# A change to a kernel

A Trainium2 kernel in Tile for eight cores. Each change is traced through the code before it is run; then its result is given, and at the end why.

## The inputs

From the reference program:

~~~python
D_MODEL = 1024
BATCH = 1
SEQ = 1024
DEPTH = 2
HEAD_DIM = 64
N_GROUPS = 4
GROUP_WIDTH = D_MODEL // N_GROUPS
N_GROUP_HEADS = GROUP_WIDTH // HEAD_DIM
N_IN_SLICES = 13
D_IN = N_IN_SLICES * GROUP_WIDTH
D_FF = 4 * D_MODEL
CONV_WIDTH = 4
RG_LRU_C = 8.0
RET_CHUNK = 128
HGRN_CHUNK = 64
SB_BLOCK = 128
ROPE_BASE = 10000.0
LN_EPS = 1e-5
NORM_EPS = 1e-6
GATE_FLOOR = 1e-30
DEEPNORM_ALPHA = (2 * DEPTH) ** 0.25
DEEPNORM_BETA = (8 * DEPTH) ** -0.25
kernel_name = "hybrid_rglru_retention_stickbreak_hgrn2"
_drawn_inputs = setup_float32
def setup_float32(seed: int = 0) -> dict:
    key = jax.random.key(0)
    ks = jax.random.split(key, 24)
    f32 = jnp.float32
    nrm = lambda k, shape, s: jax.random.normal(k, shape, f32) * s
    lam_u = jax.random.uniform(ks[10], (DEPTH, GROUP_WIDTH), f32, minval=0.9, maxval=0.999)
    lam_p = lam_u ** (1.0 / RG_LRU_C)
    return {
        "x": jax.random.normal(ks[0], (BATCH, SEQ, D_MODEL), f32),
        "ln_in_g": 1.0 + nrm(ks[1], (D_MODEL,), 0.02),
        "ln_in_b": nrm(ks[2], (D_MODEL,), 0.02),
        "w_in": nrm(ks[3], (DEPTH, D_MODEL, D_IN), D_MODEL ** -0.5),
        "conv_w": nrm(ks[4], (DEPTH, CONV_WIDTH, GROUP_WIDTH), CONV_WIDTH ** -0.5),
        "conv_b": nrm(ks[5], (DEPTH, GROUP_WIDTH), 0.02),
        "rg_wa": nrm(ks[6], (DEPTH, N_GROUP_HEADS, HEAD_DIM, HEAD_DIM), HEAD_DIM ** -0.5),
        "rg_ba": nrm(ks[7], (DEPTH, N_GROUP_HEADS, HEAD_DIM), 0.1),
        "rg_wx": nrm(ks[8], (DEPTH, N_GROUP_HEADS, HEAD_DIM, HEAD_DIM), HEAD_DIM ** -0.5),
        "rg_bx": nrm(ks[9], (DEPTH, N_GROUP_HEADS, HEAD_DIM), 0.1),
        "rg_lambda": jnp.log(lam_p) - jnp.log1p(-lam_p),
        "ret_norm_g": 1.0 + nrm(ks[11], (DEPTH, GROUP_WIDTH), 0.02),
        "hgrn_lb_logits": nrm(ks[12], (DEPTH, GROUP_WIDTH), 0.5),
        "hgrn_norm_g": 1.0 + nrm(ks[13], (DEPTH, GROUP_WIDTH), 0.02),
        "w_out": nrm(ks[14], (DEPTH, D_MODEL, D_MODEL), D_MODEL ** -0.5 * DEEPNORM_BETA),
        "ln1_g": 1.0 + nrm(ks[15], (DEPTH, D_MODEL), 0.02),
        "ln1_b": nrm(ks[16], (DEPTH, D_MODEL), 0.02),
        "w_up": nrm(ks[17], (DEPTH, D_MODEL, D_FF), D_MODEL ** -0.5),
        "w_down": nrm(ks[18], (DEPTH, D_FF, D_MODEL), D_FF ** -0.5 * DEEPNORM_BETA),
        "ln2_g": 1.0 + nrm(ks[19], (DEPTH, D_MODEL), 0.02),
        "ln2_b": nrm(ks[20], (DEPTH, D_MODEL), 0.02),
    }
def setup_float32(seed=0):
    import zlib
    import numpy as np
    out = dict(_drawn_inputs(seed))
    spreads = {}
    factors = {'conv_b': 3.026, 'rg_ba': 8.0, 'rg_bx': 8.0, 'ret_norm_g': 8.0, 'hgrn_norm_g': 8.0}
    for name, (base, spread) in spreads.items():
        noise = np.random.default_rng([zlib.crc32(name.encode()), seed]).standard_normal(out[name].shape)
        drawn = base * np.exp(spread * noise) if base else spread * noise
        out[name] = __import__('jax').numpy.asarray(drawn.astype(out[name].dtype))
    for name, factor in factors.items():
        out[name] = (out[name] * factor).astype(out[name].dtype)
    return out
def setup_inputs():
    return {k: jnp.asarray(v).astype(jnp.bfloat16) for k, v in setup_float32(0).items()}
~~~

## The kernel

This version passes the check below. Parts that the changes do not touch are left out, as marked.

~~~python
import math
import ml_dtypes
import numpy as np
import concourse.bass as bass
from concourse import mybir
BF = mybir.dt.bfloat16
F32 = mybir.dt.float32
AF = mybir.ActivationFunctionType
OP = mybir.AluOpType
GROUPS = [list(range(8))]
ALPHA = 4.0 ** 0.25
NEG = -1e30
AX, AG_, RQ, RK, RV, RG, SQ, SK, SV, DQ, DF, DV, DG = range(13)
def input_shard_spec():
    return {"x": (None, ("core_a", "core_b", "hbm"), None)}
def _constants():
    i = np.arange(128)
    ident = np.eye(128)
    tri = -(i[:, None] >= i[None, :]).astype(np.float64)
    negones = -np.ones((128, 128))
    same = (i[:, None] // 64 == i[None, :] // 64).astype(np.float64)
    avg = same / 64.0
# ... lines 23 to 30 left out
    for lv in range(7):
# ... lines 32 to 38 left out
    cb = np.concatenate([ident, tri, negones, avg, center, perm] + masks + [trimask], axis=1)
# ... lines 40 to 43 left out
    qdec = np.exp(lg[head][:, :, None] * (i[None, None, :] + 1.0))
    kdec = np.exp(lg[None, :] * (127.0 - i[:, None]))
    cf = np.concatenate([ident, dec.reshape(128, 512), qdec.reshape(128, 256), kdec], axis=1)
    inv = 10000.0 ** (-np.arange(0, 64, 2) / 64.0)
    pc = np.zeros((8, 128, 256 + 32 + 16 + 8))
# ... lines 49 to 56 left out
        pc[r] = np.concatenate(
            [
                np.cos(ang),
                np.sin(ang),
                np.broadcast_to(np.repeat(m, 4), (128, 32)),
                wret.reshape(128, 16),
# ... lines 63 to 72 left out
NSLOT = 22
DEPTH_DMA = 3
def kernel(tc, ins, outs):
    nc = tc.nc
    V, S, T, P = nc.vector, nc.scalar, nc.tensor, nc.gpsimd
    cb_np, cf_np, pc_np = _constants()
    cb_d = nc.inline_tensor(cb_np, name="cb_tab")
# ... lines 80 to 83 left out
    pid_v = nc.vector.partition_id()
    from contextlib import ExitStack
    with ExitStack() as st:
        cp = st.enter_context(tc.sbuf_pool(name="const", bufs=1))
        wp = st.enter_context(tc.sbuf_pool(name="weights", bufs=1))
        ap = st.enter_context(tc.sbuf_pool(name="acts", bufs=1))
        sp = st.enter_context(tc.sbuf_pool(name="small", bufs=2))
        pp = st.enter_context(tc.psum_pool(name="psum", bufs=4))
        def bank(dt=F32, n=512):
            return pp.tile([128, n], dt, tag="ps", name="ps")
        def bank2():
            return pp.tile([128, 2, 512], F32, tag="pb", name="pb", bufs=2)
        def t2(name, dt=BF, n=256):
            return ap.tile([128, n], dt, tag=name, name=name)
        j2 = lambda t_: t_.rearrange("p (j t) -> p j t", j=2)
        win_order = [AX, SK, SV, DF, DQ, DV, SQ, RK, RV, RQ, AG_, RG, DG]
        cb = cp.tile([128, 15 * 128], BF, name="cb")
        pc = cp.tile([128, 312], F32, name="pc")
        cf = cp.tile([128, 900], F32, name="cf")
        rows = {}
        def src_of(l, kind, i):
            if kind == "in":
                return ins["w_in"][l, :, 256 * i : 256 * i + 256].rearrange("(k p) c -> p k c", p=128)
            if kind == "up":
                return ins["w_up"][l, :, 256 * i : 256 * i + 256].rearrange("(k p) c -> p k c", p=128)
            w = ins["w_out" if kind == "out" else "w_down"]
            return w[l, 256 * i : 256 * i + 256, :].rearrange("(k p) c -> p k c", p=128)
        stream = []
        for l in range(2):
            for q, s_ in enumerate(win_order):
                stream.append((l, "in", s_))
                if l == 0 and q == 2:
                    stream.append((0, "const", "cb"))
                    stream.append((0, "const", "pc"))
                if l == 0 and q == 6:
                    stream.append((0, "const", "cf"))
            if l == 0:
                stream += [(0, "row", "ln_in_g"), (0, "row", "ln_in_b")]
            stream += [(l, "out", i) for i in range(4)]
            stream += [(l, "row", "ln1_g"), (l, "row", "ln1_b")]
            stream += [(l, "up", i) for i in range(16)]
            stream += [(l, "down", i) for i in range(16)]
            stream += [(l, "row", "ln2_g"), (l, "row", "ln2_b")]
        units, dmas = {}, []
        state = {"next": 0, "live": 0}
        def pump():
            while state["next"] < len(stream):
                l, kind, i = stream[state["next"]]
                if kind in ("in", "up", "out", "down"):
                    if state["live"] >= NSLOT:
                        return
                    state["live"] += 1
                    shape = [128, 8, 256] if kind in ("in", "up") else [128, 2, 1024]
                    t_ = wp.tile(shape, BF, name="w", tag="w", bufs=NSLOT)
                    units[l, kind, i] = t_
                    d = nc.sync.dma_start(out=t_[:], in_=src_of(l, kind, i))
                elif kind == "row":
                    t_ = cp.tile([128, 1024], BF, name=i + str(l), tag="lnv" + i[-1], bufs=2)
                    rows[i, l] = t_
                    src = ins[i][None, :] if i.startswith("ln_in") else ins[i][l : l + 1, :]
                    d = nc.sync.dma_start(out=t_[:], in_=src.broadcast_to([128, 1024]))
                elif i == "cb":
                    d = nc.sync.dma_start(out=cb[:, 128:], in_=cb_d[:, 128:])
                elif i == "pc":
                    d = nc.sync.dma_start(out=pc[:], in_=pc_d[bass.ds(pid_s * 128, 128), :])
                else:
                    d = nc.sync.dma_start(out=cf[:], in_=cf_d[:, :])
                if len(dmas) >= DEPTH_DMA:
                    tc.add_manual_dep(
                        d.ins,
                        dmas[-DEPTH_DMA].ins.name,
                        mybir.DependencyInfo(mybir.DependencyClass.Sync, mybir.DependencyReason.DATA),
                        reason="bounded weight prefetch",
                    )
                dmas.append(d)
                state["next"] += 1
        def done_unit():
            state["live"] -= 1
            pump()
        xt = ap.tile([128, 1024], BF, name="xt", tag="xt")
        nc.sync.dma_start(out=xt[:], in_=x[0, :, :])
        nc.scalar.dma_start(out=cb[:, 0:128], in_=cb_d[:, 0:128])
        lnrow = cp.tile([80, 128], BF, name="lnrow")
        for q, nm in enumerate(("ln_in_g", "ln_in_b")):
            nc.scalar.dma_start(out=lnrow[8 * q : 8 * q + 8, :], in_=ins[nm][:].rearrange("(k p) -> k p", p=128))
        prow = cp.tile([44, 128], BF, name="prow")
        nc.scalar.dma_start(out=prow[0:16, :], in_=ins["conv_w"][:, :, :].rearrange("l t (j p) -> (l t j) p", p=128))
        nc.scalar.dma_start(out=prow[16:20, :], in_=ins["conv_b"][:, :].rearrange("l (j p) -> (l j) p", p=128))
        nc.scalar.dma_start(out=prow[20:24, :], in_=ins["rg_ba"][:, :, :].rearrange("l (j u) i -> (l j) (u i)", u=2))
        nc.scalar.dma_start(out=prow[24:28, :], in_=ins["rg_bx"][:, :, :].rearrange("l (j u) i -> (l j) (u i)", u=2))
        nc.scalar.dma_start(out=prow[28:32, :], in_=ins["rg_lambda"][:, :].rearrange("l (j p) -> (l j) p", p=128))
        nc.scalar.dma_start(out=prow[32:36, :], in_=ins["ret_norm_g"][:, :].rearrange("l (j p) -> (l j) p", p=128))
        nc.scalar.dma_start(out=prow[36:40, :], in_=ins["hgrn_lb_logits"][:, :].rearrange("l (j p) -> (l j) p", p=128))
        nc.scalar.dma_start(out=prow[40:44, :], in_=ins["hgrn_norm_g"][:, :].rearrange("l (j p) -> (l j) p", p=128))
        for q, nm in enumerate(("ln1_g", "ln1_b", "ln2_g", "ln2_b")):
            nc.scalar.dma_start(
                out=lnrow[16 + 16 * q : 32 + 16 * q, :], in_=ins[nm][:, :].rearrange("l (k p) -> (l k) p", p=128)
            )
        gw = {}
        for nm in ("rg_wa", "rg_wx"):
            t_ = cp.tile([128, 2, 2, 128], BF, name=nm)
            P.memset(t_[:], 0.0)
            for u in range(2):
                nc.scalar.dma_start(
                    out=t_[64 * u : 64 * u + 64, :, :, 64 * u : 64 * u + 64],
                    in_=ins[nm][:, :, :, :].rearrange("l (j u) i o -> u i l j o", u=2)[u],
                )
            gw[nm] = t_
        pump()
        ident = cb[:, 0:128]
# ... lines 194 to 198 left out
        hmask = [cb[:, 768 + 128 * k : 896 + 128 * k] for k in range(8)]
        trimask = cb[:, 1792:1920]
        cosT, sinT = pc[:, 0:128], pc[:, 128:256]
# ... lines 202 to 206 left out
        qdec = cf[:, 640:896].rearrange("p (j t) -> p j t", j=2)
        kdec = cf[:, 896:900]
        mhalf = cp.tile([128, 4], F32, name="mhalf")
        V.memset(mhalf[:], -0.5)
        zeros = cp.tile([128, 128], F32, name="zeros")
        V.memset(zeros[:], 0.0)
        zrow = cp.tile([1, 256], BF, name="zrow")
        V.memset(zrow[:], 0.0)
        sst = cp.tile([128, 2, 2, 128], BF, name="sst")
        P.memset(sst[:], 0.0)
        lncol = cp.tile([128, 80], F32, name="lncol")
        par = cp.tile([128, 44], F32, name="par")
        pcol = lambda base, l, j: par[:, base + 2 * l + j : base + 2 * l + j + 1]
        def lncols(nm, l, k):
            if nm == "ln_in":
                return lncol[:, k : k + 1], lncol[:, 8 + k : 9 + k]
            b_ = 16 if nm == "ln1" else 48
            return lncol[:, b_ + 8 * l + k : b_ + 8 * l + k + 1], lncol[:, b_ + 16 + 8 * l + k : b_ + 17 + 8 * l + k]
        def ln_stats(src):
            stt = sp.tile([128, 2, 6], F32, tag="bn", name="bn")
            for c in range(2):
                V.bn_stats(stt[:, c, :], src[:, 512 * c : 512 * c + 512])
            mv = sp.tile([128, 2], F32, tag="mv", name="mv")
            V.bn_aggr(mv[:], stt[:].rearrange("p a b -> p (a b)"))
            rs = sp.tile([128, 1], F32, tag="rs", name="rs")
            V.tensor_scalar_add(rs[:], mv[:, 1:2], 1e-5)
            P.tensor_tensor(rs[:], rs[:], mhalf[:, 0:1], OP.pow)
            return mv[:, 0:1], rs[:]
        def layer_norm(src, nm, l):
            mean, rs = ln_stats(src)
            n = ap.tile([128, 1024], BF, tag="ln_n", name="ln_n")
            hT = ap.tile([128, 8, 128], BF, tag="hT", name="hT")
            tp = bank(BF, 1024)
            for c in range(2):
                cs = slice(512 * c, 512 * c + 512)
                V.tensor_scalar(n[:, cs], src[:, cs], mean, rs, OP.subtract, OP.mult)
                for k in range(4 * c, 4 * c + 4):
                    T.transpose(tp[:, 128 * k : 128 * k + 128], n[:, 128 * k : 128 * k + 128], ident)
            for k in range(8):
                g_, b_ = lncols(nm, l, k)
                if k in (1, 3, 6):
                    S.activation(hT[:, k, :], tp[:, 128 * k : 128 * k + 128], AF.Identity, scale=g_, bias=b_)
                else:
                    V.tensor_scalar(hT[:, k, :], tp[:, 128 * k : 128 * k + 128], g_, b_, OP.mult, OP.add)
            def residual():
                g, b = rows[nm + "_g", l], rows[nm + "_b", l]
                h = ap.tile([128, 1024], F32, tag="hres", name="hres")
                for c in range(2):
                    cs = slice(512 * c, 512 * c + 512)
                    P.tensor_scalar(h[:, cs], src[:, cs], mean, rs, OP.subtract, OP.mult)
                    P.tensor_tensor(h[:, cs], h[:, cs], g[:, cs], OP.mult)
                    P.tensor_tensor(h[:, cs], h[:, cs], b[:, cs], OP.add)
                return h
            return hT, residual
        def rstd_cols(o2):
            vps = bank()
            for j in range(2):
                T.matmul(
                    vps[:, 2 * j : 2 * j + 2], lhsT=o2[:, 128 * j : 128 * j + 128], rhs=avg[:, 0:128:64],
                    start=True, stop=True,
                )
            v4 = sp.tile([128, 4], F32, tag="v4", name="v4")
            V.tensor_scalar_add(v4[:], vps[:, 0:4], 1e-6)
            P.tensor_tensor(v4[:], v4[:], mhalf[:], OP.pow)
            r4 = t2("rst", F32)
            V.tensor_copy(
                r4[:].rearrange("p (h e) -> p h e", h=4), v4[:].unsqueeze(2).to_broadcast([128, 4, 64])
            )
            rps = bank()
            for j in range(2):
                T.transpose(rps[:, 128 * j : 128 * j + 128], r4[:, 128 * j : 128 * j + 128], identf)
            return rps
        lastmm = {}
        def mixers(l, hT, residual):
            def proj_ch(s_):
                ps = bank()
                w = units[l, "in", s_]
                for j in range(2):
                    for k in range(8):
                        lastmm[s_] = T.matmul(
                            ps[:, 128 * j : 128 * j + 128],
                            lhsT=w[:, k, 128 * j : 128 * j + 128],
                            rhs=hT[:, k, :],
                            start=k == 0,
                            stop=k == 7,
                        )
                done_unit()
                return ps
            def proj_row(s_):
                ps = bank()
                w = units[l, "in", s_]
                for k in range(8):
                    lastmm[s_] = T.matmul(ps[:, 0:256], lhsT=hT[:, k, :], rhs=w[:, k, :], start=k == 0, stop=k == 7)
                done_unit()
                return ps
            dcw = ap.tile([128, 8, 128], BF, tag="dcw", name="dcw")
# ... lines 303 to 309 left out
            xa = ap.tile([128, 2, 132], BF, tag="xa", name="xa")
            S.copy(xa[:, :, 3:131], j2(ps[:, 0:256]))
            hs = ap.tile([128, 6], BF, tag="hs", name="hs")
            V.tensor_copy(j2(hs[:]), xa[:, :, 128:131])
            hr = ap.tile([128, 9, 6], BF, tag="hr", name="hr")
            V.memset(hr[:, 0:1, :], 0.0)
            with tc.collective(replica_groups=GROUPS, shared_outs=[hr[:]], sems=1) as cc:
                inc = cc.remote_dma_broadcast_einops(
                    hr[:, 1:9, :], hs[:], remote_sem=cc.sems[0], repeat="R p f -> S p R f"
                )
                cc.wait_inc(cc.sems[0], inc, acquire=[hr[:]])
            kvs = ap.tile([128, 512], BF, tag="kvs", name="kvs")
            ps = proj_ch(SK)
            S.copy(kvs[:, 0:256], ps[:, 0:256])
            ps = proj_row(SV)
            V.tensor_copy(kvs[:, 256:512], ps[:, 0:256])
            kvr = ap.tile([128, 8, 512], BF, tag="kvr", name="kvr")
            with tc.collective(replica_groups=GROUPS, shared_outs=[kvr[:]], sems=1) as cc:
                inc = cc.remote_dma_broadcast_einops(
                    kvr[:], kvs[:], remote_sem=cc.sems[0], repeat="R p f -> S p R f"
                )
                cc.wait_inc(cc.sems[0], inc, acquire=[kvr[:]])
# ... lines 332 to 358 left out
            sc = ap.tile([128, 8], F32, tag="sc", name="sc")
            stt = ap.tile([128, 256], BF, tag="stt", name="stt")
            V.memset(sc[:, 6:8], 0.0)
            amask = []
            amall = ap.tile([128, 8, 512], BF, tag="ffT", name="amall")
            seg = f0
            hg = []
            for lv in range(8):
# ... lines 367 to 379 left out
                if lv > 0:
# ... lines 381 to 388 left out
                    if lv < 7:
                        ns = ap.tile([128, nb], F32, tag=f"seg{lv}", name=f"seg{lv}")
                        V.tensor_mul(ns[:], sv[:, :, 0], sv[:, :, 1])
                        seg = ns
                    else:
                        V.tensor_mul(sc[:, 0:2], sv[:, :, 0], sv[:, :, 1])
                am = amall[:, lv, :]
                hg.append(
                    V.tensor_mul(
                        am.rearrange("p (u j t) -> p u j t", u=2, j=2),
                        sps[:, :, c0 : c0 + 256].rearrange("p u (j t) -> p u j t", j=2),
                        hmask[lv].unsqueeze(1).unsqueeze(1).to_broadcast([128, 2, 2, 128]),
                    )
                )
                amask.append(am)
            def rope(s_, scale, nm):
                ps = proj_ch(s_)
                raw = t2("rraw")
                S.mul(raw[:], ps[:, 0:256], scale)
                pp_ = bank()
                T.matmul(pp_[:, 0:256], lhsT=perm, rhs=raw[:], start=True, stop=True)
                c_ = t2("rcos", F32)
                s2 = t2("rsin", F32)
                P.tensor_tensor(j2(c_[:]), j2(raw[:]), cosT.unsqueeze(1).to_broadcast([128, 2, 128]), OP.mult)
                V.tensor_mul(j2(s2[:]), j2(pp_[:, 0:256]), sinT.unsqueeze(1).to_broadcast([128, 2, 128]))
                r_ = t2(nm)
                V.tensor_add(r_[:], c_[:], s2[:])
                return r_
# ... lines 417 to 420 left out
            rq = rope(RQ, 1.0, "rq")
            rqd = t2("rqd")
            P.tensor_tensor(j2(rqd[:]), j2(rq[:]), qdec, OP.mult)
            with tc.issue_after(hg[1].ins):
                V.tensor_copy(xa[:, :, 0:3], hr[:, bass.ds(pid_v, 1), :].rearrange("p o (j t) -> p (o j) t", j=2))
            with tc.issue_after(lastmm[SQ].ins):
                ps = bank()
                for j in range(2):
# ... lines 429 to 470 left out
            P.tensor_tensor(x2[:], g_a[:], g_a[:], OP.mult)
            P.tensor_scalar(x2[:], x2[:], 0.044715, 1.0, OP.mult, OP.add)
            P.tensor_tensor(x2[:], x2[:], g_a[:], OP.mult)
            S.activation(th[:], x2[:], AF.Tanh, scale=math.sqrt(2.0 / math.pi))
            V.scalar_tensor_tensor(g_a[:], th[:], 1.0, g_a[:], OP.add, OP.mult)
            def silu2(s_, nm, base):
                ps = proj_ch(s_)
                g_, t_ = t2(nm), t2("silu_t")
                S.activation(t_[:], ps[:, 0:256], AF.Tanh, scale=0.5)
                V.scalar_tensor_tensor(g_[:], t_[:], 1.0, ps[:, 0:256], OP.add, OP.mult)
                for j in range(2):
                    js = slice(128 * j, 128 * j + 128)
                    V.tensor_scalar(g_[:, js], g_[:, js], pcol(base, l, j), 0.5, OP.mult, OP.mult)
                return g_
            g_r = silu2(RG, "g_r", 32)
            g_d = silu2(DG, "g_d", 40)
# ... lines 487 to 520 left out
            S.copy(stt[:], kvps[:, 0:256])
            str_ = ap.tile([128, 8, 256], BF, tag="str", name="str")
            scr = ap.tile([128, 8, 8], F32, tag="scr", name="scr")
            with tc.collective(replica_groups=GROUPS, shared_outs=[str_[:], scr[:]], sems=2) as cc:
                i1 = cc.remote_dma_broadcast_einops(
                    scr[:], sc[:], remote_sem=cc.sems[0], repeat="R p f -> S p R f"
                )
                i2 = cc.remote_dma_broadcast_einops(
                    str_[:], stt[:], remote_sem=cc.sems[1], repeat="R p f -> S p R f"
                )
                cc.wait_inc(cc.sems[0], i1, acquire=[scr[:]])
                cc.wait_inc(cc.sems[1], i2, acquire=[str_[:]])
            hres = residual()
# ... lines 534 to 544 left out
            ram = ap.tile([128, 512], BF, tag="ram", name="ram")
# ... lines 546 to 549 left out
            lall = ap.tile([128, 4, 2, 2, 256], BF, tag="lall", name="lall")
            def zmm(ps, q, opened):
                for kk in range(2):
                    kb = blks[2 * q + kk]
                    if kb is None:
                        for u in range(2):
                            T.matmul(
                                ps[:, u, 0:256].rearrange("p (j t) -> p j t", j=2),
                                lhsT=ident,
                                rhs=trimask.unsqueeze(1).to_broadcast([128, 2, 128]),
                                start=not opened,
                                stop=False,
                            )
                    for j in range(2):
                        for u in range(2):
                            us = slice(64 * u, 64 * u + 64)
                            c0 = 256 * kk + 128 * j
                            k_ = kvs[us, 128 * j : 128 * j + 128] if kb is None else kvr[us, kb, 128 * j : 128 * j + 128]
                            T.matmul(
                                ps[:, u, c0 : c0 + 128], lhsT=k_, rhs=sq[us, 128 * j : 128 * j + 128],
                                start=kb is not None and not opened,
                                stop=(kk == 1 and j == 1) if opened else (kb is not None or j == 1),
                            )
            def masked_act(dst, ps, q, fn):
                for kk in range(2):
                    kb = blks[2 * q + kk]
                    kw = {} if kb is None else {"bias": sbias[:, kb : kb + 1]}
                    S.activation(dst[:, q, :, kk, :], ps[:, :, 256 * kk : 256 * kk + 256], fn, **kw)
            with tc.issue_after(lastmm[DG].ins):
# ... lines 579 to 582 left out
            lsuf = ap.tile([128, 4, 2, 2, 256], BF, tag="lsuf", name="lsuf")
# ... lines 584 to 588 left out
            wt = ap.tile([128, 8, 4], F32, tag="wt", name="wt")
            fh = ap.tile([128, 8, 4], F32, tag="fh", name="fh")
# ... lines 591 to 597 left out
            prd = ap.tile([128, 8, 256], BF, tag="prd", name="prd")
# ... lines 599 to 604 left out
            P.tensor_tensor(
# ... lines 606 to 610 left out
            hp = ap.tile([128, 2, 8], F32, tag="hp", name="hp")
            hin = ap.tile([128, 2], F32, tag="hin", name="hin")
# ... lines 613 to 619 left out
            wall = ap.tile([128, 4, 2, 2, 256], BF, tag="wall", name="wall")
            ph2 = []
            def phase2(q):
                ps = bank2()
                c0 = 256 if q == 0 else 0
# ... lines 625 to 638 left out
            def wv(q):
                for kk in range(2):
                    kb = blks[2 * q + kk]
                    for h in range(4):
                        j, u = h // 2, h % 2
                        v_ = kvs[:, 256 + 64 * h : 320 + 64 * h] if kb is None else kvr[:, kb, 256 + 64 * h : 320 + 64 * h]
                        T.matmul(
                            yps[64 * u : 64 * u + 64, 128 * j : 128 * j + 128],
                            lhsT=v_,
                            rhs=wall[:, q, u, kk, 128 * j : 128 * j + 128],
                            start=False,
                            stop=kb == 0 and j == 1,
                        )
            for q in range(4):
                phase2(q)
            def inter(c_, qt, ams, vt):
                ops = bank()
                for j in range(2):
# ... lines 657 to 670 left out
            with tc.issue_after(ph2[3].ins):
# ... lines 672 to 693 left out
            V.tensor_mul(yb[:], rst[:, 0:256], g_r[:])
            rst = rstd_cols(od2)
            yd = t2("yd")
            V.tensor_mul(yd[:], rst[:, 0:256], g_d[:])
# ... lines 698 to 702 left out
        ln_first = layer_norm_first = None
        tpar = bank(BF, 1024)
        T.transpose(tpar[:, 0:80], lnrow[:, :], ident[0:80, 0:80])
        V.tensor_copy(lncol[:], tpar[:, 0:80])
        hT, residual = layer_norm(xt, "ln_in", 0)
        T.transpose(tpar[:, 128:172], prow[:, :], ident[0:44, 0:44])
        V.tensor_copy(par[:], tpar[:, 128:172])
        ls4 = cp.tile([128, 8], F32, name="ls4")
        S.activation(ls4[:, 0:4], par[:, 28:32], AF.Softplus, scale=-1.0)
        V.tensor_scalar_mul(ls4[:, 4:8], ls4[:, 0:4], 4.0)
        V.tensor_scalar_mul(ls4[:, 0:4], ls4[:, 0:4], -4.0)
        hb = cp.tile([128, 20], F32, name="hb")
        V.tensor_scalar_mul(hb[:, 0:8], par[:, 20:28], 0.5)
        V.memset(hb[:, 8:20], 0.5)
        lbd = cp.tile([128, 2], F32, name="lbd")
        V.tensor_sub(lbd[:], par[:, 38:40], par[:, 36:38])
        S.activation(lbd[:], lbd[:], AF.Tanh, scale=0.5)
        V.tensor_scalar(hb[:, 10:12], lbd[:], 0.25, 0.75, OP.mult, OP.add)
        V.tensor_scalar(hb[:, 14:16], lbd[:], -0.25, 0.25, OP.mult, OP.add)
        V.tensor_scalar_mul(hb[:, 18:20], hb[:, 14:16], -1.0)
        V.memset(hb[:, 16:18], -0.5)
        for l in range(2):
            ys, hres = mixers(l, hT, residual)
            r1 = ap.tile([128, 1024], F32, tag="res", name="res")
# ... lines 727 to 743 left out
            ffT = ap.tile([128, 32, 128], BF, tag="ffT", name="ffT")
            for g in range(8):
# ... lines 746 to 757 left out
                rl = sp.tile([128, 512], BF, tag="relu", name="relu")
                S.activation(rl[:], ps[:], AF.Relu)
                V.tensor_mul(ffT[:, 4 * g : 4 * g + 4, :].rearrange("p a b -> p (a b)"), rl[:], rl[:])
            dps = bank2()
            def down(k, c):
                T.matmul(
                    dps[:, c, :], lhsT=ffT[:, k, :], rhs=units[l, "down", k // 2][:, k % 2, 512 * c : 512 * c + 512],
                    start=k == 0, stop=k == 31,
                )
# ... lines 767 to 776 left out
            r2 = ap.tile([128, 1024], F32, tag="res", name="res")
# ... lines 778 to 783 left out
        mean, rs = ln_stats(r2)
        g, b = rows["ln2_g", 1], rows["ln2_b", 1]
        fin = [ap.tile([128, 8, 512], BF, tag=f"{'lall' if c else 'wall'}", name=f"fin{c}") for c in range(2)]
        h = ap.tile([128, 1024], BF, tag="ln_n", name="hfin")
        nf = ap.tile([128, 1024], F32, tag="hres", name="nfin")
# ... lines 789 to 794 left out
        with tc.collective(replica_groups=GROUPS, shared_outs=[t_[:] for t_ in fin], sems=2) as cc:
# ... lines 796 to 801 left out
            for q in range(2):
                cc.wait_inc(cc.sems[q], incs[q], acquire=[fin[q][:]])
        for q in range(2):
            nc.sync.dma_start(
# ... lines 806 to 808 left out
~~~

## The check

Each version is built for the chip and then run in the instruction-level simulator with its race detector on. The run must end, and the outputs must be finite and agree with the reference within bounds. A version can fail by a data race, a semaphore race, a deadlock, NaN or inf, wrong values, a read of memory that it has not written, or a refusal by the build. The simulator fills memory that was never written with NaN and refuses most reads of bytes that still belong to an earlier tile. Tile gives a tile its slot at its first write; tiles of one tag take their slots in the order in which the code first writes them, while other ready work may be reordered; a deadlock over slots is found when the kernel is built.

## Change 1, to the kernel above

~~~diff
--- before.py
+++ after.py
@@ -108,22 +108,6 @@
                 return ins["w_up"][l, :, 256 * i : 256 * i + 256].rearrange("(k p) c -> p k c", p=128)
             w = ins["w_out" if kind == "out" else "w_down"]
             return w[l, 256 * i : 256 * i + 256, :].rearrange("(k p) c -> p k c", p=128)
-        stream = []
-        for l in range(2):
-            for q, s_ in enumerate(win_order):
-                stream.append((l, "in", s_))
-                if l == 0 and q == 2:
-                    stream.append((0, "const", "cb"))
-                    stream.append((0, "const", "pc"))
-                if l == 0 and q == 6:
-                    stream.append((0, "const", "cf"))
-            if l == 0:
-                stream += [(0, "row", "ln_in_g"), (0, "row", "ln_in_b")]
-            stream += [(l, "out", i) for i in range(4)]
-            stream += [(l, "row", "ln1_g"), (l, "row", "ln1_b")]
-            stream += [(l, "up", i) for i in range(16)]
-            stream += [(l, "down", i) for i in range(16)]
-            stream += [(l, "row", "ln2_g"), (l, "row", "ln2_b")]
         units, dmas = {}, []
         state = {"next": 0, "live": 0}
         def pump():
@@ -137,6 +121,10 @@
                     t_ = wp.tile(shape, BF, name="w", tag="w", bufs=NSLOT)
                     units[l, kind, i] = t_
                     d = nc.sync.dma_start(out=t_[:], in_=src_of(l, kind, i))
+                elif kind == "small":
+                    i()
+                    state["next"] += 1
+                    continue
                 elif kind == "row":
                     t_ = cp.tile([128, 1024], BF, name=i + str(l), tag="lnv" + i[-1], bufs=2)
                     rows[i, l] = t_
@@ -162,33 +150,57 @@
             pump()
         xt = ap.tile([128, 1024], BF, name="xt", tag="xt")
         nc.sync.dma_start(out=xt[:], in_=x[0, :, :])
-        nc.scalar.dma_start(out=cb[:, 0:128], in_=cb_d[:, 0:128])
-        lnrow = cp.tile([80, 128], BF, name="lnrow")
+        nc.sync.dma_start(out=cb[:, 0:128], in_=cb_d[:, 0:128])
+        lnrow_in = cp.tile([16, 128], BF, name="lnrow_in")
         for q, nm in enumerate(("ln_in_g", "ln_in_b")):
-            nc.scalar.dma_start(out=lnrow[8 * q : 8 * q + 8, :], in_=ins[nm][:].rearrange("(k p) -> k p", p=128))
+            nc.sync.dma_start(out=lnrow_in[8 * q : 8 * q + 8, :], in_=ins[nm][:].rearrange("(k p) -> k p", p=128))
+        lnrow = cp.tile([64, 128], BF, name="lnrow")
         prow = cp.tile([44, 128], BF, name="prow")
-        nc.scalar.dma_start(out=prow[0:16, :], in_=ins["conv_w"][:, :, :].rearrange("l t (j p) -> (l t j) p", p=128))
-        nc.scalar.dma_start(out=prow[16:20, :], in_=ins["conv_b"][:, :].rearrange("l (j p) -> (l j) p", p=128))
-        nc.scalar.dma_start(out=prow[20:24, :], in_=ins["rg_ba"][:, :, :].rearrange("l (j u) i -> (l j) (u i)", u=2))
-        nc.scalar.dma_start(out=prow[24:28, :], in_=ins["rg_bx"][:, :, :].rearrange("l (j u) i -> (l j) (u i)", u=2))
-        nc.scalar.dma_start(out=prow[28:32, :], in_=ins["rg_lambda"][:, :].rearrange("l (j p) -> (l j) p", p=128))
-        nc.scalar.dma_start(out=prow[32:36, :], in_=ins["ret_norm_g"][:, :].rearrange("l (j p) -> (l j) p", p=128))
-        nc.scalar.dma_start(out=prow[36:40, :], in_=ins["hgrn_lb_logits"][:, :].rearrange("l (j p) -> (l j) p", p=128))
-        nc.scalar.dma_start(out=prow[40:44, :], in_=ins["hgrn_norm_g"][:, :].rearrange("l (j p) -> (l j) p", p=128))
-        for q, nm in enumerate(("ln1_g", "ln1_b", "ln2_g", "ln2_b")):
-            nc.scalar.dma_start(
-                out=lnrow[16 + 16 * q : 32 + 16 * q, :], in_=ins[nm][:, :].rearrange("l (k p) -> (l k) p", p=128)
-            )
-        gw = {}
-        for nm in ("rg_wa", "rg_wx"):
-            t_ = cp.tile([128, 2, 2, 128], BF, name=nm)
-            P.memset(t_[:], 0.0)
-            for u in range(2):
-                nc.scalar.dma_start(
-                    out=t_[64 * u : 64 * u + 64, :, :, 64 * u : 64 * u + 64],
-                    in_=ins[nm][:, :, :, :].rearrange("l (j u) i o -> u i l j o", u=2)[u],
-                )
-            gw[nm] = t_
+        gw = {nm: cp.tile([128, 2, 2, 128], BF, name=nm) for nm in ("rg_wa", "rg_wx")}
+        for nm in gw:
+            P.memset(gw[nm][:], 0.0)
+        def load_params():
+            pr = lambda nm, pat, **kw: ins[nm].rearrange(pat, **kw)
+            nc.sync.dma_start(out=prow[0:16, :], in_=ins["conv_w"][:, :, :].rearrange("l t (j p) -> (l t j) p", p=128))
+            nc.sync.dma_start(out=prow[16:20, :], in_=ins["conv_b"][:, :].rearrange("l (j p) -> (l j) p", p=128))
+            nc.sync.dma_start(out=prow[20:24, :], in_=ins["rg_ba"][:, :, :].rearrange("l (j u) i -> (l j) (u i)", u=2))
+            nc.sync.dma_start(out=prow[24:28, :], in_=ins["rg_bx"][:, :, :].rearrange("l (j u) i -> (l j) (u i)", u=2))
+            for q, nm in enumerate(("rg_lambda", "ret_norm_g", "hgrn_lb_logits", "hgrn_norm_g")):
+                nc.sync.dma_start(
+                    out=prow[28 + 4 * q : 32 + 4 * q, :], in_=ins[nm][:, :].rearrange("l (j p) -> (l j) p", p=128)
+                )
+        def load_gates():
+            for nm in gw:
+                for u in range(2):
+                    nc.sync.dma_start(
+                        out=gw[nm][64 * u : 64 * u + 64, :, :, 64 * u : 64 * u + 64],
+                        in_=ins[nm][:, :, :, :].rearrange("l (j u) i o -> u i l j o", u=2)[u],
+                    )
+        def load_lnrows():
+            for q, nm in enumerate(("ln1_g", "ln1_b", "ln2_g", "ln2_b")):
+                nc.sync.dma_start(
+                    out=lnrow[16 * q : 16 * q + 16, :], in_=ins[nm][:, :].rearrange("l (k p) -> (l k) p", p=128)
+                )
+        stream = []
+        for l in range(2):
+            for q, s_ in enumerate(win_order):
+                stream.append((l, "in", s_))
+                if l == 0 and q == 2:
+                    stream.append((0, "const", "cb"))
+                    stream.append((0, "small", load_gates))
+                    stream.append((0, "const", "pc"))
+                if l == 0 and q == 6:
+                    stream.append((0, "const", "cf"))
+                    stream.append((0, "small", load_lnrows))
+                if l == 0 and q == 0:
+                    stream.append((0, "small", load_params))
+            if l == 0:
+                stream += [(0, "row", "ln_in_g"), (0, "row", "ln_in_b")]
+            stream += [(l, "out", i) for i in range(4)]
+            stream += [(l, "row", "ln1_g"), (l, "row", "ln1_b")]
+            stream += [(l, "up", i) for i in range(16)]
+            stream += [(l, "down", i) for i in range(16)]
+            stream += [(l, "row", "ln2_g"), (l, "row", "ln2_b")]
         pump()
         ident = cb[:, 0:128]
         tri = cb[:, 128:256]
@@ -253,7 +265,7 @@
                 h = ap.tile([128, 1024], F32, tag="hres", name="hres")
                 for c in range(2):
                     cs = slice(512 * c, 512 * c + 512)
-                    P.tensor_scalar(h[:, cs], src[:, cs], mean, rs, OP.subtract, OP.mult)
+                    V.tensor_scalar(h[:, cs], src[:, cs], mean, rs, OP.subtract, OP.mult)
                     P.tensor_tensor(h[:, cs], h[:, cs], g[:, cs], OP.mult)
                     P.tensor_tensor(h[:, cs], h[:, cs], b[:, cs], OP.add)
                 return h
@@ -277,6 +289,11 @@
                 T.transpose(rps[:, 128 * j : 128 * j + 128], r4[:, 128 * j : 128 * j + 128], identf)
             return rps
         lastmm = {}
+        def last_trigger():
+            return next(
+                i for i in reversed(nc.cur_bb.bb.instructions)
+                if isinstance(i, mybir.InstRemoteDMABroadcastHostgenTriggerAnt)
+            )
         def mixers(l, hT, residual):
             def proj_ch(s_):
                 ps = bank()
@@ -309,25 +326,19 @@
             ps = proj_ch(AX)
             xa = ap.tile([128, 2, 132], BF, tag="xa", name="xa")
             S.copy(xa[:, :, 3:131], j2(ps[:, 0:256]))
-            hs = ap.tile([128, 6], BF, tag="hs", name="hs")
-            V.tensor_copy(j2(hs[:]), xa[:, :, 128:131])
-            hr = ap.tile([128, 9, 6], BF, tag="hr", name="hr")
-            V.memset(hr[:, 0:1, :], 0.0)
-            with tc.collective(replica_groups=GROUPS, shared_outs=[hr[:]], sems=1) as cc:
-                inc = cc.remote_dma_broadcast_einops(
-                    hr[:, 1:9, :], hs[:], remote_sem=cc.sems[0], repeat="R p f -> S p R f"
-                )
-                cc.wait_inc(cc.sems[0], inc, acquire=[hr[:]])
-            kvs = ap.tile([128, 512], BF, tag="kvs", name="kvs")
+            kvs = ap.tile([128, 518], BF, tag="kvs", name="kvs")
+            kvr = ap.tile([128, 9, 518], BF, tag="kvr", name="kvr")
+            V.memset(kvr[:, 0, 512:518], 0.0)
+            V.tensor_copy(j2(kvs[:, 512:518]), xa[:, :, 128:131])
             ps = proj_ch(SK)
             S.copy(kvs[:, 0:256], ps[:, 0:256])
             ps = proj_row(SV)
             V.tensor_copy(kvs[:, 256:512], ps[:, 0:256])
-            kvr = ap.tile([128, 8, 512], BF, tag="kvr", name="kvr")
-            with tc.collective(replica_groups=GROUPS, shared_outs=[kvr[:]], sems=1) as cc:
+            with tc.collective(replica_groups=GROUPS, shared_outs=[kvr[:]], sems=1, stream="kv") as cc:
                 inc = cc.remote_dma_broadcast_einops(
-                    kvr[:], kvs[:], remote_sem=cc.sems[0], repeat="R p f -> S p R f"
-                )
+                    kvr[:, 1:9, :], kvs[:], remote_sem=cc.sems[0], repeat="R p f -> S p R f"
+                )
+                kv_ins = last_trigger()
                 cc.wait_inc(cc.sems[0], inc, acquire=[kvr[:]])
             ps = proj_ch(DF)
             tf = t2("tf", F32)
@@ -356,8 +367,9 @@
             ps = proj_ch(SQ)
             sq = t2("sq")
             S.mul(sq[:], ps[:, 0:256], 0.125)
-            sc = ap.tile([128, 8], F32, tag="sc", name="sc")
-            stt = ap.tile([128, 256], BF, tag="stt", name="stt")
+            sst32 = ap.tile([128, 136], F32, tag="stt", name="stt")
+            stt = sst32[:, 0:128].bitcast(BF)
+            sc = sst32[:, 128:136]
             V.memset(sc[:, 6:8], 0.0)
             amask = []
             amall = ap.tile([128, 8, 512], BF, tag="ffT", name="amall")
@@ -393,13 +405,16 @@
                     else:
                         V.tensor_mul(sc[:, 0:2], sv[:, :, 0], sv[:, :, 1])
                 am = amall[:, lv, :]
-                hg.append(
-                    V.tensor_mul(
-                        am.rearrange("p (u j t) -> p u j t", u=2, j=2),
-                        sps[:, :, c0 : c0 + 256].rearrange("p u (j t) -> p u j t", j=2),
-                        hmask[lv].unsqueeze(1).unsqueeze(1).to_broadcast([128, 2, 2, 128]),
-                    )
-                )
+                amv = am.rearrange("p (u j t) -> p u j t", u=2, j=2)
+                msk = hmask[lv].unsqueeze(1).unsqueeze(1).to_broadcast([128, 2, 2, 128])
+                spv = sps[:, :, c0 : c0 + 256]
+                if lv % 2:
+                    raw = sp.tile([128, 512], BF, tag="relu", name="hraw")
+                    S.copy(raw[:].rearrange("p (u c) -> p u c", u=2), spv)
+                    with tc.issue_after(kv_ins):
+                        P.tensor_tensor(amv, raw[:].rearrange("p (u j t) -> p u j t", u=2, j=2), msk, OP.mult)
+                else:
+                    hg.append(V.tensor_mul(amv, spv.rearrange("p u (j t) -> p u j t", j=2), msk))
                 amask.append(am)
             def rope(s_, scale, nm):
                 ps = proj_ch(s_)
@@ -409,7 +424,8 @@
                 T.matmul(pp_[:, 0:256], lhsT=perm, rhs=raw[:], start=True, stop=True)
                 c_ = t2("rcos", F32)
                 s2 = t2("rsin", F32)
-                P.tensor_tensor(j2(c_[:]), j2(raw[:]), cosT.unsqueeze(1).to_broadcast([128, 2, 128]), OP.mult)
+                with tc.issue_after(kv_ins):
+                    P.tensor_tensor(j2(c_[:]), j2(raw[:]), cosT.unsqueeze(1).to_broadcast([128, 2, 128]), OP.mult)
                 V.tensor_mul(j2(s2[:]), j2(pp_[:, 0:256]), sinT.unsqueeze(1).to_broadcast([128, 2, 128]))
                 r_ = t2(nm)
                 V.tensor_add(r_[:], c_[:], s2[:])
@@ -420,9 +436,10 @@
             S.copy(rv[:], ps[:, 0:256])
             rq = rope(RQ, 1.0, "rq")
             rqd = t2("rqd")
-            P.tensor_tensor(j2(rqd[:]), j2(rq[:]), qdec, OP.mult)
             with tc.issue_after(hg[1].ins):
-                V.tensor_copy(xa[:, :, 0:3], hr[:, bass.ds(pid_v, 1), :].rearrange("p o (j t) -> p (o j) t", j=2))
+                V.tensor_copy(
+                    xa[:, :, 0:3], kvr[:, bass.ds(pid_v, 1), 512:518].rearrange("p o (j t) -> p (o j) t", j=2)
+                )
             with tc.issue_after(lastmm[SQ].ins):
                 ps = bank()
                 for j in range(2):
@@ -468,22 +485,19 @@
             ps = proj_ch(AG_)
             g_a, x2, th = t2("g_a"), t2("x2"), t2("th")
             S.copy(g_a[:], ps[:, 0:256])
-            P.tensor_tensor(x2[:], g_a[:], g_a[:], OP.mult)
-            P.tensor_scalar(x2[:], x2[:], 0.044715, 1.0, OP.mult, OP.add)
-            P.tensor_tensor(x2[:], x2[:], g_a[:], OP.mult)
+            V.tensor_mul(x2[:], g_a[:], g_a[:])
+            V.tensor_scalar(x2[:], x2[:], 0.044715, 1.0, OP.mult, OP.add)
+            V.tensor_mul(x2[:], x2[:], g_a[:])
             S.activation(th[:], x2[:], AF.Tanh, scale=math.sqrt(2.0 / math.pi))
             V.scalar_tensor_tensor(g_a[:], th[:], 1.0, g_a[:], OP.add, OP.mult)
-            def silu2(s_, nm, base):
+            def silu2(s_, nm):
                 ps = proj_ch(s_)
                 g_, t_ = t2(nm), t2("silu_t")
                 S.activation(t_[:], ps[:, 0:256], AF.Tanh, scale=0.5)
                 V.scalar_tensor_tensor(g_[:], t_[:], 1.0, ps[:, 0:256], OP.add, OP.mult)
-                for j in range(2):
-                    js = slice(128 * j, 128 * j + 128)
-                    V.tensor_scalar(g_[:, js], g_[:, js], pcol(base, l, j), 0.5, OP.mult, OP.mult)
                 return g_
-            g_r = silu2(RG, "g_r", 32)
-            g_d = silu2(DG, "g_d", 40)
+            g_r = silu2(RG, "g_r")
+            g_d = silu2(DG, "g_d")
             S.activation(sqv[:], sqv[:], AF.Sqrt)
             u_ = t2("u_", F32)
             V.scalar_tensor_tensor(u_[:], ti[:], 1.0, xc[:], OP.add, OP.mult)
@@ -518,19 +532,19 @@
                         start=True,
                         stop=True,
                     )
-            S.copy(stt[:], kvps[:, 0:256])
-            str_ = ap.tile([128, 8, 256], BF, tag="str", name="str")
-            scr = ap.tile([128, 8, 8], F32, tag="scr", name="scr")
-            with tc.collective(replica_groups=GROUPS, shared_outs=[str_[:], scr[:]], sems=2) as cc:
-                i1 = cc.remote_dma_broadcast_einops(
-                    scr[:], sc[:], remote_sem=cc.sems[0], repeat="R p f -> S p R f"
-                )
-                i2 = cc.remote_dma_broadcast_einops(
-                    str_[:], stt[:], remote_sem=cc.sems[1], repeat="R p f -> S p R f"
-                )
-                cc.wait_inc(cc.sems[0], i1, acquire=[scr[:]])
-                cc.wait_inc(cc.sems[1], i2, acquire=[str_[:]])
-            hres = residual()
+            S.copy(stt, kvps[:, 0:256])
+            str32 = ap.tile([128, 8, 136], F32, tag="str", name="str")
+            str_ = str32[:, :, 0:128].bitcast(BF)
+            scr = str32[:, :, 128:136]
+            with tc.collective(replica_groups=GROUPS, shared_outs=[str32[:]], sems=1, stream="st") as cc:
+                inc = cc.remote_dma_broadcast_einops(
+                    str32[:], sst32[:], remote_sem=cc.sems[0], repeat="R p f -> S p R f"
+                )
+                st_ins = last_trigger()
+                cc.wait_inc(cc.sems[0], inc, acquire=[str32[:]])
+            with tc.issue_after(st_ins):
+                hres = residual()
+                P.tensor_tensor(j2(rqd[:]), j2(rq[:]), qdec, OP.mult)
             sps = bank2()
             for h in range(4):
                 j, u = h // 2, h % 2
@@ -564,7 +578,7 @@
                         for u in range(2):
                             us = slice(64 * u, 64 * u + 64)
                             c0 = 256 * kk + 128 * j
-                            k_ = kvs[us, 128 * j : 128 * j + 128] if kb is None else kvr[us, kb, 128 * j : 128 * j + 128]
+                            k_ = kvs[us, 128 * j : 128 * j + 128] if kb is None else kvr[us, kb + 1, 128 * j : 128 * j + 128]
                             T.matmul(
                                 ps[:, u, c0 : c0 + 128], lhsT=k_, rhs=sq[us, 128 * j : 128 * j + 128],
                                 start=kb is not None and not opened,
@@ -575,7 +589,7 @@
                     kb = blks[2 * q + kk]
                     kw = {} if kb is None else {"bias": sbias[:, kb : kb + 1]}
                     S.activation(dst[:, q, :, kk, :], ps[:, :, 256 * kk : 256 * kk + 256], fn, **kw)
-            with tc.issue_after(lastmm[DG].ins):
+            with tc.issue_after(lastmm[RQ].ins):
                 for q in range(4):
                     ps = bank2()
                     zmm(ps, q, False)
@@ -586,6 +600,8 @@
                 prev = lall[:, 0, :, 0, :] if q == 1 else lsuf[:, q - 1, :, 1, :]
                 V.tensor_add(lsuf[:, q, :, 0, :], prev, lall[:, q - 1, :, 1, :])
                 lsl.append(V.tensor_add(lsuf[:, q, :, 1, :], lsuf[:, q, :, 0, :], lall[:, q, :, 0, :]))
+            if l == 0:
+                late_params()
             wt = ap.tile([128, 8, 4], F32, tag="wt", name="wt")
             fh = ap.tile([128, 8, 4], F32, tag="fh", name="fh")
             with tc.issue_after(lsl[0].ins):
@@ -602,7 +618,7 @@
                 wret.unsqueeze(3).to_broadcast([128, 8, 2, 64]),
                 OP.mult,
             )
-            P.tensor_tensor(
+            V.tensor_tensor(
                 prd[:, :, 128:256].rearrange("p r (c e) -> p r c e", c=2),
                 str_[:, :, 128:256].rearrange("p r (c e) -> p r c e", c=2),
                 wt[:, :, 0:2].unsqueeze(3).to_broadcast([128, 8, 2, 64]),
@@ -641,7 +657,7 @@
                     kb = blks[2 * q + kk]
                     for h in range(4):
                         j, u = h // 2, h % 2
-                        v_ = kvs[:, 256 + 64 * h : 320 + 64 * h] if kb is None else kvr[:, kb, 256 + 64 * h : 320 + 64 * h]
+                        v_ = kvs[:, 256 + 64 * h : 320 + 64 * h] if kb is None else kvr[:, kb + 1, 256 + 64 * h : 320 + 64 * h]
                         T.matmul(
                             yps[64 * u : 64 * u + 64, 128 * j : 128 * j + 128],
                             lhsT=v_,
@@ -668,6 +684,10 @@
                                 start=False, stop=q_ == len(ams) - 1,
                             )
                 return ops
+            def gain_mul(y, rst, base, g_):
+                for j in range(2):
+                    js = slice(128 * j, 128 * j + 128)
+                    V.scalar_tensor_tensor(y[:, js], rst[:, js], pcol(base, l, j), g_[:, js], OP.mult, OP.mult)
             with tc.issue_after(ph2[3].ins):
                 sps = bank()
                 for R in range(8):
@@ -691,36 +711,39 @@
             V.tensor_mul(g_r[:], cps[:, 0:256], g_r[:])
             rst = rstd_cols(o2)
             yb = t2("yb")
-            V.tensor_mul(yb[:], rst[:, 0:256], g_r[:])
+            gain_mul(yb, rst, 32, g_r)
             rst = rstd_cols(od2)
             yd = t2("yd")
-            V.tensor_mul(yd[:], rst[:, 0:256], g_d[:])
+            gain_mul(yd, rst, 40, g_d)
             for q in range(4):
                 wv(q)
             yc = t2("yc")
             S.copy(yc[:], yps[:, 0:256])
             return [ya, yb, yc, yd], hres
-        ln_first = layer_norm_first = None
         tpar = bank(BF, 1024)
-        T.transpose(tpar[:, 0:80], lnrow[:, :], ident[0:80, 0:80])
-        V.tensor_copy(lncol[:], tpar[:, 0:80])
-        hT, residual = layer_norm(xt, "ln_in", 0)
+        T.transpose(tpar[:, 0:16], lnrow_in[:, :], ident[0:16, 0:16])
+        V.tensor_copy(lncol[:, 0:16], tpar[:, 0:16])
         T.transpose(tpar[:, 128:172], prow[:, :], ident[0:44, 0:44])
         V.tensor_copy(par[:], tpar[:, 128:172])
         ls4 = cp.tile([128, 8], F32, name="ls4")
         S.activation(ls4[:, 0:4], par[:, 28:32], AF.Softplus, scale=-1.0)
+        hT, residual = layer_norm(xt, "ln_in", 0)
         V.tensor_scalar_mul(ls4[:, 4:8], ls4[:, 0:4], 4.0)
         V.tensor_scalar_mul(ls4[:, 0:4], ls4[:, 0:4], -4.0)
         hb = cp.tile([128, 20], F32, name="hb")
         V.tensor_scalar_mul(hb[:, 0:8], par[:, 20:28], 0.5)
-        V.memset(hb[:, 8:20], 0.5)
-        lbd = cp.tile([128, 2], F32, name="lbd")
-        V.tensor_sub(lbd[:], par[:, 38:40], par[:, 36:38])
-        S.activation(lbd[:], lbd[:], AF.Tanh, scale=0.5)
-        V.tensor_scalar(hb[:, 10:12], lbd[:], 0.25, 0.75, OP.mult, OP.add)
-        V.tensor_scalar(hb[:, 14:16], lbd[:], -0.25, 0.25, OP.mult, OP.add)
-        V.tensor_scalar_mul(hb[:, 18:20], hb[:, 14:16], -1.0)
-        V.memset(hb[:, 16:18], -0.5)
+        V.tensor_scalar_mul(par[:, 32:36], par[:, 32:36], 0.5)
+        V.tensor_scalar_mul(par[:, 40:44], par[:, 40:44], 0.5)
+        def late_params():
+            lbd = cp.tile([128, 2], F32, name="lbd")
+            V.tensor_sub(lbd[:], par[:, 38:40], par[:, 36:38])
+            S.activation(lbd[:], lbd[:], AF.Tanh, scale=0.5)
+            V.tensor_scalar(hb[:, 10:12], lbd[:], 0.25, 0.75, OP.mult, OP.add)
+            V.tensor_scalar(hb[:, 14:16], lbd[:], -0.25, 0.25, OP.mult, OP.add)
+            V.tensor_scalar_mul(hb[:, 18:20], hb[:, 14:16], -1.0)
+            tpl = bank(BF, 1024)
+            T.transpose(tpl[:, 0:64], lnrow[:, :], ident[0:64, 0:64])
+            V.tensor_copy(lncol[:, 16:80], tpl[:, 0:64])
         for l in range(2):
             ys, hres = mixers(l, hT, residual)
             r1 = ap.tile([128, 1024], F32, tag="res", name="res")
~~~

### Trace

1. The hunks in order.
   - `stream` moves below new loaders and gains `"small"` entries; `pump` gains a branch for them.
   - Start-up DMAs move from `nc.scalar` to `nc.sync`. `lnrow` splits into `lnrow_in` [16,128] and `lnrow` [64,128]. `prow` and `gw` are filled by closures.
   - `residual`'s first op moves from `P` to `V`. `last_trigger` is new.
   - `hs`/`hr` and one collective vanish; `kvs` becomes [128,518], `kvr` [128,9,518].
   - `sc`/`stt` become views of `sst32`; `scr`/`str_` become views of `str32`, sent with one semaphore.
   - Odd `lv` masking goes through `raw` (tag `relu`) to Pool; `hg` gets even levels only.
   - `rqd`'s write moves late. Gelu products and one `prd` product move to `V`. The gain moves from `silu2` to `gain_mul`.
   - `kvr` is indexed `kb + 1`; the `zmm` pin moves from DG to RQ.
   - `late_params` is new; two `hb` memsets disappear.

2. Does `pump` still walk correctly? `pump` reads `stream` as a closure and its first call follows the assignment. Entry 0 is `(0,"in",AX)` and entry 1 is `load_params`. `i()` runs, `next` becomes 2, then `continue`: no `live` increment and no append to `dmas`. The first pump stops when `live` is 22, after 13 `in`, 4 `out` and 5 `up` units. `load_gates` (after q=2) and `load_lnrows` (after q=6) therefore both run in that first call. Every small load precedes its reader in program order.

3. Are all rows written? `prow`: 0:16, 16:20, 20:24, 24:28, then 28, 32, 36 and 40, four each, up to 44. The order lambda, ret_norm, lb_logits, hgrn_norm matches the old offsets. `lnrow`: `16*q` for q=0..3 covers 0:64. `lnrow_in` covers 0:16. `gw` is memset on Pool before the block DMA; these writes overlap, and Tile orders the pair from its access history.

4. Do the columns land where `lncols` looks? `lnrow_in` goes to `lncol[:, 0:16]`, which the first `layer_norm` reads after the copy. Old row 16+16q is new row 16q, and `tpl[:, 0:64]` goes to `lncol[:, 16:80]`: ln1_g 16:32, ln1_b 32:48, ln2_g 48:64, ln2_b 64:80. That agrees with `b_` of 16 or 48 and the +16 offset. `late_params` is traced inside `mixers(0)`, before `ln1` of layer 0 can be normalised.

5. Can `tpl` starve tag `ps` (four slots)? It has one transpose and one copy as its accessors, so its release needs only PE and VectorE. It would fail only if four older banks were held by later work; the printed code around it holds no such set. The left-out lines 579 to 619 are not settled here.

6. Halo. Core r reads `kvr[:, r, 512:518]`. Rank s lands in `kvr[:, 1+s]`, so core r gets rank r-1 and core 0 gets slot 0, zeroed by `V.memset(kvr[:, 0, 512:518], 0.0)`. Slot 0's columns 0:512 are unwritten; the two other printed readers use `kb + 1`, with `kb` a rank, hence never slot 0. `kvs` is complete before sending: 0:256 from SK, 256:512 from SV, 512:518 from `xa`. Remote writes to 1:9 do not touch the memset's bytes. In layer 1 the memset waits for the release of layer 0's `kvr`, whose last printed readers are in `wv`.

7. Packed state. `sst32` is 136 fp32: 128 fp32 words hold 256 bf16, and 8 hold `sc`. Both views start at 4-byte multiples. `S.copy(stt, ...)` fills the first part; `sc` 6:8 is memset and 0:2 is written at lv=7. Columns 2:6 are written in left-out lines, which already had to fill `sc` before it was sent whole. At the receiver, `str32[:, :, 0:128].bitcast(BF)` has row step 272 elements and the same bytes. One wait with `acquire=[str32[:]]` covers both views.

8. Odd masks. ScalarE reads PSUM `spv`, [128,2,256], into `raw`; Pool then touches SBUF only, as the Trainium skill's PSUM rules demand. With two `relu` slots, lv=5 waits for Pool's lv=1 product, which is queued behind `kv_ins`. That trigger needs `kvs`, produced by AX, SK and SV, all before `lv` starts. No edge leads back, so there is no cycle. `hg[1]` is now the lv=2 product and exists; it only orders.

9. Does moving `rqd` behind `st_ins` close a cycle? The trigger needs `stt` from `kvps` and `sc`. No printed producer of those reads `rqd`; `inter` is later. `rq` keeps its slot until this read. `zmm` behind RQ still takes its `kvr` data dependency from Tile.

10. Gains. Before, g was multiplied by gain and 0.5 in `silu2`. Now `par[:, 32:36]` and `par[:, 40:44]` are halved once, for both layers, and `gain_mul` multiplies `rst` by that gain and by `g_`. The product is the same. `rst` is the only PSUM tensor input, and the scalar is a [128,1] SBUF column. `lbd` reads 36:40, which are not halved.

11. Who writes `hb` now? 0:8 stays; 10:12, 14:16 and 18:20 come from `late_params`, for layer 1. The removed lines `V.memset(hb[:, 8:20], 0.5)` and `V.memset(hb[:, 16:18], -0.5)` were the sole writers of 8:10, 12:14 and 16:18, the layer-0 pairs. A layer-0 read of them would be a read of unwritten memory. No printed line reads `hb`; its readers lie in left-out lines, so this question stays open. The same lines decide whether layer 0 reads 10:12 early. Dropping both layer-0 constants while deferring exactly the layer-1 columns fits a layer 0 that uses immediates, but nothing printed proves it.

12. Remaining places. `V.tensor_scalar` in `residual` takes SBUF operands with fp32 column scalars. `prd` and gelu on VectorE are SBUF only. `last_trigger` is called directly after the `kv` and `st` broadcasts are issued, so it should find each one's trigger.

13. Weighing. No printed line carries a fault. The riskiest printed access is the dynamic halo read, closed by the slot-0 memset and `acquire=[kvr[:]]`. The unresolved risk is `hb` 8:10, 12:14 and 16:18, which would show as a read of unwritten memory in layer 0. On the printed lines the forecast is a pass, with reduced confidence.

Verdict before the run: it passes the check (chance of passing: 62 in 100).

### Result

The version passed the check.

## Why change 1 passed

A near version produced NaN or inf:

~~~text
concourse.bass_interp.WorkerFailure: Worker process crashed during simulation: 1 (exit code 1), 2 (exit code 1), 3 (exit code 1), 4 (exit code 1), 5 (exit code 1), 6 (exit code 1)
Worker 1 raised bass_rust.NonfiniteError: stt_398 has 1 nan elements, 0.0028722426470588233%
(The other workers' errors are in this exception's `raised`, and on stderr.)
~~~

From that version to this one:

~~~diff
--- before.py
+++ after.py
@@ -368,6 +368,7 @@
             sq = t2("sq")
             S.mul(sq[:], ps[:, 0:256], 0.125)
-            stt = ap.tile([128, 272], BF, tag="stt", name="stt")
-            sc = stt[:, 256:272].bitcast(F32)
+            sst32 = ap.tile([128, 136], F32, tag="stt", name="stt")
+            stt = sst32[:, 0:128].bitcast(BF)
+            sc = sst32[:, 128:136]
             V.memset(sc[:, 6:8], 0.0)
             amask = []
@@ -532,13 +533,14 @@
                         stop=True,
                     )
-            S.copy(stt[:, 0:256], kvps[:, 0:256])
-            str_ = ap.tile([128, 8, 272], BF, tag="str", name="str")
-            scr = str_[:, :, 256:272].bitcast(F32)
-            with tc.collective(replica_groups=GROUPS, shared_outs=[str_[:]], sems=1, stream="st") as cc:
+            S.copy(stt, kvps[:, 0:256])
+            str32 = ap.tile([128, 8, 136], F32, tag="str", name="str")
+            str_ = str32[:, :, 0:128].bitcast(BF)
+            scr = str32[:, :, 128:136]
+            with tc.collective(replica_groups=GROUPS, shared_outs=[str32[:]], sems=1, stream="st") as cc:
                 inc = cc.remote_dma_broadcast_einops(
-                    str_[:], stt[:], remote_sem=cc.sems[0], repeat="R p f -> S p R f"
+                    str32[:], sst32[:], remote_sem=cc.sems[0], repeat="R p f -> S p R f"
                 )
                 st_ins = last_trigger()
-                cc.wait_inc(cc.sems[0], inc, acquire=[str_[:]])
+                cc.wait_inc(cc.sems[0], inc, acquire=[str32[:]])
             with tc.issue_after(st_ins):
                 hres = residual()
~~~

The near version broke at the packed state message, which carries bf16 `stt` and fp32 `sc` in one tile. The near version allocated `[128, 272]` in `BF` and sent `stt[:]`, so each fp32 of `sc` went out as two bf16 elements. The low half of a finite fp32 word holds mantissa bits only, and some values of those bits spell a bf16 NaN.

The message fits: 128 × 272 = 34816 elements, and 1/34816 is 0.0028722%. The tile was thus counted as bf16 and exactly one element was NaN. An unwritten column would have been at least 128 elements. The message does not name the reading instruction; it is likely the broadcast, the one printed access of the whole tile as bf16.

This version allocates `sst32 = ap.tile([128, 136], F32, ...)` and sends `sst32[:]`. The eight `sc` words are read as the fp32 values they are. The other 128 words each hold two bf16; the upper one supplies the fp32 exponent field, so such a word is non-finite only if that bf16 already is. `str32` is typed the same way at the receiver. The bytes laid out are the same in both versions; only the dtype under which the send is checked differs. That finiteness is tested by dtype comes from the message.

On a chip. No chip run of this version is shown, and a pass in the simulator leaves that open.

The trace in hindsight. The outcome was reached without the deciding reason. Step 7 is the step on this place: it checked offsets, row step 272 and the single wait, all correctly, but the near version would satisfy that check too. It did not ask as which dtype the send reads the mixed bytes. Step 13 then ranked the halo read as riskiest.

One clause of step 11 is false: a printed line does read `hb`, namely `V.tensor_scalar_mul(hb[:, 18:20], hb[:, 14:16], -1.0)` in `late_params`. It reads only columns written just before it, so the doubt about the layer-0 pairs was still rightly left open. The result settles step 11's doubt as far as the simulator sees: layer 0 made no read of the unwritten `hb` 8:10, 12:14 or 16:18. It also settles step 5: the build found no slot deadlock around `tpl`. Steps 5, 7 (columns 2:6 of `sc`) and 11 rested partly on left-out lines.

To carry over. When values of two dtypes are packed into one tile and sent whole, check under which dtype the transfer reads each part. Low halves of finite fp32 words can read as bf16 NaN, while finite bf16 pairs read as finite fp32.
